# A change to a kernel

A Trainium2 kernel in Tile. Each change is traced through the code before it is run; then its result is given, and at the end why.

## The inputs

From the reference program:

~~~python
D_MODEL = 1024
BATCH = 1
SEQ = 256
DEPTH = 2
GRID_W = 64
CTX_LEN = 256
EPS = 1e-6
ROPE_THETA = 10000.0
ROT_DIM = 32
Q_BLOCK = 128
DA_HEADS = 6
DA_DIM = ROT_DIM
DA_VDIM = 2 * DA_DIM
DA_W = DA_HEADS * DA_VDIM
MLA_HEADS = 6
MLA_Q_RANK = 256
MLA_KV_RANK = 128
MLA_NOPE = 64
MLA_ROPE = ROT_DIM
MLA_VDIM = 64
MLA_W = MLA_HEADS * MLA_VDIM
HG_HEADS = 4
HG_KDIM = 128
HG_VDIM = 64
HG_CHUNK = 64
HG_KW = HG_HEADS * HG_KDIM
HG_VW = HG_HEADS * HG_VDIM
FORGET_FLOOR = 1e-30
D_MIX = DA_W + MLA_W + HG_VW
D_IN = 3 * DA_W + MLA_Q_RANK + MLA_KV_RANK + MLA_ROPE + 3 * HG_KW + 2 * HG_VW
D_FF = 4 * D_MODEL
N_MOD = 6
kernel_name = 'hybrid_parallel_group_dit_block'
_drawn_inputs = setup_inputs
def setup_inputs(seed: int = 0) -> dict:
    key = jax.random.key(seed)
    ks = jax.random.split(key, 24)
    f32 = jnp.float32
    def nrm(k, shape, scale):
        return jax.random.normal(k, shape, f32) * scale
    return {
        'x': nrm(ks[0], (BATCH, SEQ, D_MODEL), 1.0),
        'c': nrm(ks[1], (BATCH, D_MODEL), 1.0),
        'ctx': nrm(ks[2], (BATCH, CTX_LEN, D_MODEL), 1.0),
        'c_ctx': nrm(ks[3], (D_MODEL,), 1.0),
        'w_mod': nrm(ks[4], (DEPTH, D_MODEL, N_MOD * D_MODEL), 0.5 * D_MODEL ** -0.5),
        'b_mod': nrm(ks[5], (DEPTH, N_MOD * D_MODEL), 0.01),
        'g_mix': 1.0 + nrm(ks[6], (DEPTH, D_MODEL), 0.05),
        'g_mlp': 1.0 + nrm(ks[7], (DEPTH, D_MODEL), 0.05),
        'w_in': nrm(ks[8], (DEPTH, D_MODEL, D_IN), D_MODEL ** -0.5),
        'w_out': nrm(ks[9], (DEPTH, D_MIX, D_MODEL), D_MIX ** -0.5),
        'da_lambda': nrm(ks[10], (DEPTH, 4, DA_DIM), 0.1),
        'da_subln_g': 1.0 + nrm(ks[11], (DEPTH, DA_VDIM), 0.05),
        'mla_g_cq': 1.0 + nrm(ks[12], (DEPTH, MLA_Q_RANK), 0.05),
        'mla_g_ckv': 1.0 + nrm(ks[13], (DEPTH, MLA_KV_RANK), 0.05),
        'mla_w_uq': nrm(ks[14], (DEPTH, MLA_Q_RANK, MLA_HEADS * (MLA_NOPE + MLA_ROPE)), MLA_Q_RANK ** -0.5),
        'mla_w_ukv': nrm(ks[15], (DEPTH, MLA_KV_RANK, MLA_HEADS * (MLA_NOPE + MLA_VDIM)), MLA_KV_RANK ** -0.5),
        'hg_lower_bounds': 1.0 + nrm(ks[16], (2, DEPTH, HG_KW), 0.1),
        'hg_norm_g': 1.0 + nrm(ks[17], (DEPTH, HG_VDIM), 0.05),
        'w_ff1': nrm(ks[18], (DEPTH, D_MODEL, D_FF), D_MODEL ** -0.5),
        'w_ff2': nrm(ks[19], (DEPTH, D_FF, D_MODEL), D_FF ** -0.5),
        'g_final': 1.0 + nrm(ks[20], (D_MODEL,), 0.05),
    }
def setup_inputs(seed=0):
    import zlib
    import numpy as np
    out = dict(_drawn_inputs(seed))
    spreads = {}
    factors = {'g_mix': 3.174,
     'da_lambda': 5.566,
     'da_subln_g': 5.664,
     'mla_g_cq': 8.0,
     'mla_g_ckv': 8.0,
     'hg_lower_bounds': 8.0,
     'hg_norm_g': 8.0}
    for name, (base, spread) in spreads.items():
        noise = np.random.default_rng([zlib.crc32(name.encode()), seed]).standard_normal(out[name].shape)
        drawn = base * np.exp(spread * noise) if base else spread * noise
        out[name] = jnp.asarray(drawn.astype(out[name].dtype))
    for name, factor in factors.items():
        out[name] = (out[name] * factor).astype(out[name].dtype)
    return out
~~~

## The kernel

This version passes the check below. Parts that the changes do not touch are left out, as marked.

~~~python
import math
from contextlib import ExitStack
import numpy as np
import concourse.bass as bass
from concourse import mybir
from concourse._compat import with_exitstack
F32 = mybir.dt.float32
F32R = mybir.dt.float32r
I32 = mybir.dt.int32
U8 = mybir.dt.uint8
AF = mybir.ActivationFunctionType
ALU = mybir.AluOpType
AX = mybir.AxisListType
DM = 1024
NTOK = 512
KT = 8
DEPTH = 2
EPS = 1e-6
MAGIC = float(0x5F3759DF)
HALF_TURN = [8 * (i // 8 ^ 1) + i % 8 for i in range(32)]
C_DAQ, C_DAK, C_DAV, C_CQ, C_CKV, C_KR, C_HQ, C_HZF, C_HZB, C_HV = (
    0, 384, 768, 1152, 1408, 1536, 1568, 2080, 2592, 3104)
def mix(t, m, base, nblk, two):
    p = t.ap[0]
    return bass.AP(t.tensor, t.offset + base, [[p[0], p[1]], [2 * m, nblk], [two, 2], [1, m]])
def mixT(t, m, base, nblk, two):
    p = t.ap[0]
    return bass.AP(t.tensor, t.offset + base, [[p[0], p[1]], [2 * m, nblk], [two, 2], [0, m]])
@with_exitstack
def net(ctx: ExitStack, tc, x, c, cx, c_ctx, w_mod, b_mod, g_mix, g_mlp, w_in, w_out, da_lambda, da_subln_g,
# ... lines 31 to 33 left out
    V, S, G, PE = nc.vector, nc.scalar, nc.gpsimd, nc.tensor
    const = ctx.enter_context(tc.tile_pool(name="const", bufs=1))
    wp = ctx.enter_context(tc.tile_pool(name="wp", bufs=1))
    ap_ = ctx.enter_context(tc.tile_pool(name="act", bufs=1))
    pp = ctx.enter_context(tc.tile_pool(name="pp", bufs=1, space=bass.MemoryType.PSUM))
    def psum(tag, shape=(128, 512)):
        return pp.tile(list(shape), F32, tag=tag, name=tag, bufs={"mm": 4, "sc": 2, "tp": 2}[tag])
    ident = const.tile([128, 128], F32, name="ident")
    cosT = const.tile([128, 256], F32, name="cosT")
    sinT = const.tile([128, 256], F32, name="sinT")
    krc = const.tile([128, 2, 32], F32, name="krc")
    krs = const.tile([128, 2, 32], F32, name="krs")
    masks = const.tile([128, 5, 32], U8, name="masks")
    ones = const.tile([128, 128], F32, name="ones")
    V.memset(ones, 1.0)
    zero28 = const.tile([128, 28], F32, name="zero28")
    V.memset(zero28, 0.0)
    comb = const.tile([128, 2], F32, name="comb")
    halves = const.tile([128, 2], F32, name="halves")
# ... lines 53 to 55 left out
    xT = const.tile([128, KT, NTOK], F32, name="xT")
    csb = const.tile([128, 2, KT], F32, name="csb")
    scm = const.tile([128, KT, 32], F32, name="scm")
    sctx = ExitStack()
    st_ = sctx.enter_context(tc.tile_pool(name="start", bufs=1))
    vec1 = st_.tile([128, 128], F32, name="vec1")
    vec2 = st_.tile([64, 128], F32, name="vec2")
    vT1 = const.tile([128, 128], F32, name="vT1")
    vT2 = const.tile([128, 34], F32, name="vT2")
    S.dma_start(out=csb[:, 0, :], in_=c[0].rearrange("(p k) -> p k", k=KT))
    S.dma_start(out=csb[:, 1, :], in_=c_ctx.rearrange("(p k) -> p k", k=KT))
    nc.sync.dma_start(out=ident, in_=k_ident)
    warm = const.tile([128, 1], F32, name="warm")
    S.activation(out=warm, in_=zero28[:, 0:1], func=AF.Sigmoid)
    xraw = []
    for t in range(4):
        xr = wp.tile([128, 1024], F32, tag="raw", name="raw", bufs=4)
# ... lines 73 to 76 left out
    G.dma_start(out=vec1[0:96, :], in_=b_mod.rearrange("l (i p) -> (l i) p", p=128))
    G.dma_start(out=vec1[96:112, :], in_=g_mix.rearrange("l (i p) -> (l i) p", p=128))
    G.dma_start(out=vec1[112:128, :], in_=g_mlp.rearrange("l (i p) -> (l i) p", p=128))
    G.dma_start(out=vec2[0:8, :], in_=g_final.rearrange("(i p) -> i p", p=128))
    G.dma_start(out=vec2[8:24, :], in_=hg_lb.rearrange("a l (i p) -> (a l i) p", p=128))
    G.dma_start(out=vec2[24:28, :], in_=g_cq.rearrange("l (i p) -> (l i) p", p=128))
    G.dma_start(out=vec2[28:30, :], in_=g_ckv)
    for hf in range(2):
        G.dma_start(out=vec2[30:32, 64 * hf:64 * hf + 64], in_=da_subln_g)
        G.dma_start(out=vec2[32:34, 64 * hf:64 * hf + 64], in_=hg_norm_g)
    csg = const.tile([128, 2, KT], F32, name="csg")
    S.activation(out=csg, in_=csb, func=AF.Sigmoid)
    V.tensor_mul(out=scm[:, :, 0:2].rearrange("p k r -> p r k"), in0=csg, in1=csb)
    modT = [const.tile([128, 2, 48], F32, name=f"modT{l}") for l in range(DEPTH)]
    Gm = [const.tile([128, 2, 2, KT], F32, name=f"Gm{l}") for l in range(DEPTH)]
    def raw_tile():
        return wp.tile([128, 1024], F32, tag="raw", name="raw", bufs=4)
    low = []
    def wunit(W, r0, ks, ranges):
        n = sum(w for _, w in ranges)
        nk = len(ks)
        raw = raw_tile()[:, 0:nk * n].rearrange("p (k f) -> p k f", k=nk)
# ... lines 99 to 106 left out
        wh = wp.tile([128, 1024], F32R, tag="wh", name="wh", bufs=3)[:, 0:nk * n].rearrange("p (k f) -> p k f", k=nk)
        wl = wp.tile([128, 1024], F32R, tag="wl", name="wl", bufs=3)[:, 0:nk * n].rearrange("p (k f) -> p k f", k=nk)
        S.copy(out=wh, in_=raw)
        (low.pop() if low else V).tensor_sub(out=wl, in0=raw, in1=wh.bitcast(F32))
        return wh, wl
    def mm3(ps, lh, ll, rh, rl, start, stop):
        PE.matmul(ps, lh, rh, start=start, stop=False)
        PE.matmul(ps, lh, rl, start=False, stop=False)
        PE.matmul(ps, ll, rh, start=False, stop=stop)
    def lin_fm(W, r0, ranges, nk, rhs, T, evac, shift=None, mid=None, late=None, order=None, fine=False, units=()):
        ncol = sum(w for _, w in ranges)
        per = min(nk, 1024 // ncol)
# ... lines 119 to 122 left out
        def with_shift(k0, wh, wl):
            for k in range(per):
                for j, w in enumerate((wh, wl)):
                    PE.matmul(sps[0:32, 0:ncol], shift[:, k0 + k, :], w[:, k, :], start=(k0 + k + j == 0),
                              stop=(k0 + k + j == nk))
        def shift_cols():
            cps = psum("tp")
            for i in range(nt):
                PE.matmul(cps[:, 2 * i:2 * i + 2], sb[0:32, 128 * i:128 * i + 128], comb[0:32, :], start=True, stop=True)
            V.tensor_copy(out=scol[:, 0:nt, :], in_=cps[:, 0:2 * nt].rearrange("p (i r) -> p i r", r=2))
        for k0 in range(0, nk, per):
# ... lines 134 to 136 left out
            if shift and end:
                with_shift(k0, wh, wl)
                sb = ap_.tile([128, 512], F32, tag="fz", name="ssb", bufs=2)
                V.tensor_copy(out=sb[0:32, 0:ncol], in_=sps[0:32, 0:ncol])
                scol = ap_.tile([128, 4, 2], F32, tag="scol", name="scol", bufs=1)
# ... lines 142 to 189 left out
    def rstd_small(ss, n, dim, tagp="rs"):
        mh = ap_.tile([128, 8], F32, tag="rs_m", name="rs_m", bufs=2)[:, 0:n]
        y = ap_.tile([128, 8], F32, tag=tagp, name=tagp, bufs=4)[:, 0:n]
        t = ap_.tile([128, 8], F32, tag="rs_t", name="rs_t", bufs=2)[:, 0:n]
        V.tensor_scalar(out=mh, in0=ss, scalar1=1.0 / dim, scalar2=EPS, op0=ALU.mult, op1=ALU.add)
        V.tensor_scalar(out=y.bitcast(I32), in0=mh.bitcast(I32), scalar1=-0.5, scalar2=MAGIC, op0=ALU.mult, op1=ALU.add)
        for _ in range(3):
            V.scalar_tensor_tensor(out=t, in0=y, scalar=-0.5, in1=y, op0=ALU.mult, op1=ALU.mult)
            V.tensor_mul(out=t, in0=t, in1=mh)
            V.scalar_tensor_tensor(out=y, in0=t, scalar=1.5, in1=y, op0=ALU.add, op1=ALU.mult)
        return y
    def rows_to_bcast(ps, rstd, n):
        for i in range(n):
            dg = ap_.tile([128, 128], F32, tag="dg", name="dg", bufs=2)
            V.tensor_copy(out=dg, in_=rstd[:, i:i + 1].to_broadcast([128, 128]))
            PE.transpose(ps[:, 128 * i:128 * i + 128], dg, ident)
    def stats(accs, n):
        ps = psum("tp")
        for i in range(n):
            for j, a in enumerate(accs):
                PE.matmul(ps[:, i:i + 1], a[:, 128 * i:128 * i + 128], ones[:, 0:1], start=(j == 0),
                          stop=(j == len(accs) - 1))
        return ps[:, 0:n]
    acc_state = {}
    def sq_update(k, T0):
        T = NTOK - T0
        q = ap_.tile([128, 512], F32, tag="nacc" if k == 0 else "ntmp", name="nsq", bufs=1 if k == 0 else 2)
        S.activation(out=q[:, 0:T], in_=xT[:, k, T0:], func=AF.Square)
        if k == 0:
            acc_state["a"] = q
        elif k < KT - 1:
            a = acc_state["a"]
            V.tensor_add(out=a[:, 0:T], in0=a[:, 0:T], in1=q[:, 0:T])
        else:
            acc_state["b"] = q
    def big_tile(nm):
        return wp.tile([128, KT, NTOK], F32R, tag="h", name=nm, bufs=2)
    def streams_of(T0):
        return [(1, 0, 256), (0, 256, 512)] if T0 == 0 else [(0, 256, 512)]
    class Norm:
        def __init__(self, l, which, T0, hh, hl):
            self.l, self.which, self.T0, self.hh, self.hl = l, which, T0, hh, hl
            self.sh0 = 0 if which == 0 else 24
            self.done = set()
            self.streams = streams_of(T0)
        def shift(self):
            src = modT[self.l][:, :, self.sh0:self.sh0 + KT].rearrange("p r k -> p k r")
            if self.T0:
                a, b = self.hh[:, :, 254:256], self.hl[:, :, 254:256]
                S.copy(out=a, in_=src)
                V.tensor_sub(out=b, in0=src, in1=a.bitcast(F32))
                return None
            a = ap_.tile([128, KT, 32], F32R, tag="shs", name="shs", bufs=1)
            S.copy(out=a[:, :, 4:32], in_=zero28.unsqueeze(1).to_broadcast([128, KT, 28]))
            S.copy(out=a[:, :, 0:2], in_=src)
            V.tensor_sub(out=a[:, :, 2:4], in0=src, in1=a[:, :, 0:2].bitcast(F32))
            return a
        def gained(self, k):
            if k not in self.done:
                self.done.add(k)
                for r, a, b in self.streams:
                    g = Gm[self.l][:, self.which, r, k:k + 1]
                    S.activation(out=self.hh[:, k, a:b], in_=xT[:, k, a:b], func=AF.Copy, scale=g)
                    V.scalar_tensor_tensor(out=self.hl[:, k, a:b], in0=xT[:, k, a:b], scalar=g,
                                           in1=self.hh[:, k, a:b].bitcast(F32), op0=ALU.mult, op1=ALU.subtract)
            x0 = self.T0 - 2 if self.T0 else 0
            return self.hh[:, k, x0:], self.hl[:, k, x0:]
        def parts(self, k):
            return self.hh[:, k, self.T0:], self.hl[:, k, self.T0:]
        def stat(self):
            n = (NTOK - self.T0) // 128
            a = acc_state["a"]
            V.tensor_add(out=a[:, 0:128 * n], in0=a[:, 0:128 * n], in1=acc_state["b"][:, 0:128 * n])
            self.rstd = rstd_small(stats([a], n), n, DM)
        def bcast(self):
            n = (NTOK - self.T0) // 128
            ps = psum("tp")
            rows_to_bcast(ps, self.rstd, n)
            self.bc = ap_.tile([128, 512], F32, tag="nacc", name="bc", bufs=1)
            S.copy(out=self.bc[:, 0:128 * n], in_=ps[:, 0:128 * n])
        def apply(self, ps, c):
            T = NTOK - self.T0
            t = ap_.tile([128, 512], F32, tag="fz", name="fz", bufs=2)[:, 0:T]
            if self.T0:
                c = ap_.tile([128, 2], F32, tag="shc", name="shc", bufs=4)
                V.tensor_copy(out=c, in_=ps[:, 0:2])
                ps = ps[:, 2:T + 2]
            V.tensor_mul(out=t, in0=ps, in1=self.bc[:, 0:T])
            return t, c
        def full(self, k):
            T0, T = self.T0, NTOK - self.T0
            t = ap_.tile([128, 512], F32, tag="ntmp", name="nt", bufs=2)
            for r, a, b in self.streams:
# ... lines 283 to 291 left out
                V.scalar_tensor_tensor(out=self.hl[:, k, a:b], in0=ts, scalar=sh, in1=hh.bitcast(F32), op0=ALU.add,
                                       op1=ALU.subtract)
        def first(self, W, ranges, evac, whole=True):
            ev = evac
            if self.T0:
                ev = lambda i, ps: evac(i, ps, 0)
            def full(ks):
                for k in ks if whole else ():
                    self.full(k)
# ... lines 301 to 315 left out
    def mod_group(l, g):
        started.append(1)
        ps = psum("mm")
# ... lines 319 to 328 left out
        sb = ap_.tile([128, 512], F32, tag="nacc", name="modsb", bufs=1)
        V.tensor_copy(out=sb, in_=ps)
# ... lines 331 to 346 left out
    def mod_beside(l):
        room = big_tile("room").bitcast(F32)
        for sub in range(6):
# ... lines 350 to 366 left out
            sb = ap_.tile([128, 512], F32, tag="fz", name="modsb", bufs=2)
# ... lines 368 to 382 left out
    def drain(g):
        for _ in g:
            pass
    xss = st_.tile([128, 4], F32, name="xss")
    for t in range(4):
        xsq = st_.tile([128, 1024], F32, tag="xsq", name="xsq", bufs=2)
        S.activation(out=xsq, in_=xraw[t], func=AF.Square, accum_out=xss[:, t:t + 1])
# ... lines 390 to 397 left out
    V.tensor_copy(out=vT1, in_=tp[:, 0:128])
# ... lines 399 to 403 left out
    def first_part(n):
        for k in range(KT):
            raw = st_.tile([128, 2, 256], F32, tag="mraw", name="mraw", bufs=24)
# ... lines 407 to 411 left out
        sb = st_.tile([128, 128], F32, tag="psb", name="psb", bufs=2)
        V.tensor_copy(out=sb, in_=mps[:, 128 * n:128 * n + 128])
# ... lines 414 to 429 left out
    def zunit():
        zunits.append(wunit(w_in[0], 0, (2 * len(zunits), 2 * len(zunits) + 1), zr))
    def zsteps(n):
        for _ in range(n):
            next(zgen)
# ... lines 435 to 448 left out
    V.tensor_copy(out=vT2, in_=tp[:, 0:34])
    V.tensor_scalar(out=vT2[:, 24:28], in0=vT2[:, 24:28], scalar1=96 ** -0.5, scalar2=None, op0=ALU.mult)
    V.tensor_add(out=comb, in0=ident[:, 0:2], in1=ident[:, 2:4])
    for tl, src in ((cosT, k_cos), (sinT, k_sin), (krc, k_krc), (krs, k_krs)):
        nc.sync.dma_start(out=tl, in_=src)
    maskf = st_.tile([128, 5, 32], F32, name="maskf")
    nc.sync.dma_start(out=maskf, in_=k_mask)
    G.tensor_copy(out=masks, in_=maskf)
    neglam = const.tile([128, DEPTH], F32, name="neglam")
    lb1 = const.tile([128, 2, 4], F32, name="lb1")
    oml = const.tile([128, 2, 4], F32, name="oml")
    lam_init = [0.8 - 0.6 * math.exp(-0.3 * l) for l in range(DEPTH)]
    def lambdas_and_bounds(pool):
        lamv = pool.tile([128, DEPTH, 4, 32], F32, name="lamv")
        lp = pool.tile([128, DEPTH, 2, 32], F32, name="lp")
        ls = pool.tile([128, DEPTH, 2], F32, name="ls")
        lbt = pool.tile([128, 2, 2, 4], F32, name="lbt")
        lbm = pool.tile([128, 2, 4], F32, name="lbm")
        G.dma_start(out=lamv, in_=da_lambda.partition_broadcast(128))
        lv = lamv.rearrange("p l (a b) d -> p l a b d", b=2)
        V.tensor_mul(out=lp, in0=lv[:, :, :, 0, :], in1=lv[:, :, :, 1, :])
        V.tensor_reduce(out=ls, in_=lp, axis=AX.X, op=ALU.add)
        S.activation(out=ls, in_=ls, func=AF.Exp)
        V.tensor_sub(out=neglam, in0=ls[:, :, 1], in1=ls[:, :, 0])
# ... lines 473 to 477 left out
        V.tensor_max(out=lbm, in0=lbv[:, :, 0, :], in1=lbv[:, :, 1, :])
        for l in range(2):
            V.tensor_sub(out=lbt[:, :, l, :], in0=lbv[:, :, l, :], in1=lbm)
        S.activation(out=lbt, in_=lbt, func=AF.Exp)
        V.tensor_add(out=lbm, in0=lbt[:, :, 0, :], in1=lbt[:, :, 1, :])
        V.reciprocal(out=lbm, in_=lbm)
        for l in range(2):
            V.tensor_mul(out=lbt[:, :, l, :], in0=lbt[:, :, l, :], in1=lbm)
        V.tensor_add(out=lb1, in0=lbt[:, :, 0, :], in1=lbt[:, :, 1, :])
        V.tensor_sub(out=lb1, in0=lb1, in1=lbt[:, :, 0, :])
        V.tensor_scalar(out=oml, in0=lb1, scalar1=-1.0, scalar2=1.0, op0=ALU.mult, op1=ALU.add)
    sctx.close()
    def fill(n=1):
        while n > 0 and fillers:
            try:
                next(fillers[0])
                n -= 1
            except StopIteration:
                fillers.pop(0)
    def fill_end():
        if fillers and started:
            while started and fillers:
                fill(1)
    def fill_all():
        while fillers:
            fill(1)
    def layer(l):
        last = l == DEPTH - 1
        T0q = 256 if last else 0
        Tq = NTOK - T0q
# ... lines 508 to 511 left out
        lp_ = lctx.enter_context(tc.tile_pool(name=f"ly{l}", bufs=1))
        dap = lctx.enter_context(tc.tile_pool(name=f"da{l}", bufs=1))
        hp = hctx.enter_context(tc.tile_pool(name=f"hg{l}", bufs=1))
        NA = N0 if l == 0 else Norm(l, 0, 0, big_tile("hh"), big_tile("hl"))
# ... lines 516 to 519 left out
        def step(g):
            try:
                next(g)
                return True
            except StopIteration:
                return False
        hg_live = [True]
        def pump(gs, n):
            for _ in range(n):
                while gs and not step(gs[0]):
                    gs.pop(0)
        Fg = [hp.tile([128, 2, 2, 2, 2, 128], F32, name=f"Fg{g}") for g in range(2)]
        KE = [hp.tile([128, 2, 2, 2, 2, 128], F32, name=f"KE{g}") for g in range(2)]
        prs = [1] if last else [0, 1]
        pr0, qt0 = prs[0], qtiles[0]
        hq = [hp.tile([128, len(prs), 2, 2, 128], F32, name=f"hq{g}") for g in range(2)]
        hv = hp.tile([128, 4, 256], F32, name="hv")
        gt = hp.tile([128, nq, 256], F32, name="gt")
        obuf = lp_.tile([128, nq, 256], F32, name="obuf") if last else raw_tile().rearrange("p (t f) -> p t f", t=4)
# ... lines 539 to 561 left out
        def ev_first(i, ps, sp=None):
            ev_z(i // 2, 0)(i % 2, ps, sp)
        def ev_hq(g):
            def ev(i, ps):
                S.copy(out=hq[g][:, :, :, i, :], in_=ps.rearrange("p (r c t) -> p r c t", c=2, t=128))
            return ev
        def ev_hv(t, ps):
            S.copy(out=hv[:, t, :], in_=ps[:, 0:256])
            if t in qtiles:
                S.activation(out=gt[:, t - qt0, :], in_=ps[:, 256:512], func=AF.Sigmoid)
                V.tensor_mul(out=gt[:, t - qt0, :], in0=gt[:, t - qt0, :], in1=ps[:, 256:512])
        hgs = {}
        D = 512
        def hg_intra(g, pr):
# ... lines 576 to 594 left out
            if withq:
                qc = hq[g][:, pr - pr0].rearrange("p c h t -> p (c h) t")
                st["QP"] = QP = hp.tile([128, 2, 4, 128], F32, tag="QP", name="QP", bufs=2)
                NR = hp.tile([128, 4, 32], F32, tag="NR", name="NR", bufs=1)
                kd = hp.tile([128, 4, 128], F32, tag="Kt", name="kd", bufs=3)
# ... lines 600 to 604 left out
            for lv, m in enumerate((1, 2, 4, 8, 16, 32, 64)):
                nb = 64 // m
                if withq:
                    if m <= 16:
                        Kt = hp.tile([128, 4, 128], F32, tag="Kt", name="Kt", bufs=3)
                        S.copy(out=Kt.rearrange("p h (b t m) -> p (h b) t m", t=2, m=m), in_=mix(kc, m, 0, 4 * nb, m + D))
                        if m in (2, 8):
                            Qt = hp.tile([128, 4, 128], F32, tag="Kt", name="Qt", bufs=3)
# ... lines 613 to 638 left out
            if withq:
                st["AT"] = AT = hp.tile([128, 4, 128], F32, tag="AT", name="AT", bufs=1 if last else 2)
# ... lines 641 to 645 left out
        def hg_inter(g, pr, Sin):
            Sf, Sb = Sin
            up = psum("sc", (128, 2, 4, 64))
            for d in range(2):
# ... lines 650 to 654 left out
                kt = hp.tile([128, 4, 128], F32, tag="Kt", name="ktok", bufs=3)
# ... lines 656 to 662 left out
            def push(d, c, Sp):
                Sn = hp.tile([128, 2, 64], F32, tag=f"S{d}", name=f"S{d}", bufs=4)
                u = up[:, d, 2 * c:2 * c + 2, :]
                if Sp is None:
                    V.tensor_copy(out=Sn, in_=u)
                else:
                    V.tensor_mul(out=Sn, in0=Sp, in1=Fg[g][:, pr, d, c, :, 0:1].to_broadcast([128, 2, 64]))
                    V.tensor_add(out=Sn, in0=u, in1=Sn)
                return Sn
# ... lines 672 to 674 left out
            if pr in prs:
                QP, AT = hgs[g, pr]["QP"], hgs[g, pr]["AT"]
# ... lines 677 to 691 left out
        def hg_gate(pr):
            o = obuf[:, 2 * (pr - pr0):2 * (pr - pr0) + 2, :].rearrange("p c (h e) -> p (c h) e", h=4)
            sq = hp.tile([128, 8, 64], F32, tag="Kt", name="osq", bufs=3)
            ss = hp.tile([128, 8], F32, tag="oss", name="oss", bufs=2)
            S.activation(out=sq, in_=o, func=AF.Square)
            V.tensor_reduce(out=ss, in_=sq, axis=AX.X, op=ALU.add)
            r = rstd_small(ss, 8, 64)
            V.tensor_mul(out=o, in0=o, in1=r.unsqueeze(2).to_broadcast([128, 8, 64]))
            V.tensor_mul(out=o, in0=o, in1=gt[:, 2 * (pr - pr0):2 * (pr - pr0) + 2, :].rearrange("p c (h e) -> p (c h) e", h=4))
# ... lines 701 to 716 left out
        dav = dap.tile([128, 4, 384], F32, name="dav")
        krt = lp_.tile([128, 4, 32], F32, name="krt")
        def ev_dav(t, ps):
# ... lines 720 to 722 left out
            else:
                i = t - 2
                ks = dap.tile([128, 32], F32, tag="ks", name="ks", bufs=2)
# ... lines 726 to 728 left out
                t2 = dap.tile([128, 2, 2, 8], F32, tag="kt2", name="kt2", bufs=2)
# ... lines 730 to 733 left out
        def rope_evac(dst, ps, n, scale=1.0):
            if n > 256:
                S.activation(out=dst[:, 0:n - 256], in_=ps[:, 0:n - 256], func=AF.Copy, scale=scale)
            xr = dap.tile([128, 256], F32, tag="rx", name="rx", bufs=1)
            S.activation(out=xr, in_=ps[:, n - 256:n], func=AF.Copy, scale=scale)
            xs = dap.tile([128, 256], F32, tag="rs", name="rs", bufs=1)
            V.stream_shuffle(out=xs, in_=xr, mask=HALF_TURN)
            V.tensor_mul(out=xr, in0=xr, in1=cosT)
            V.tensor_mul(out=xs, in0=xs, in1=sinT)
            V.tensor_add(out=dst[:, n - 256:n], in0=xs, in1=xr)
        dsc = 32 ** -0.5
        DT = []
        daqk, dsplit, dstage = [], {}, {}
        def da_split(p):
            r = []
            for t, n, tag in zip(daqk[p], (Tq, 512), ("fz", "ntmp")):
                h = ap_.tile([128, 512], F32R, tag=tag, name="dah", bufs=2)[:, 0:n]
                b = t.bitcast(F32R)
                S.copy(out=h, in_=t)
                V.tensor_sub(out=b, in0=t, in1=h.bitcast(F32))
                r.append((h, b))
            dsplit[p] = r
        def da_stage(p, h):
            (qh, ql), (kh, kl) = dsplit[p]
            pool = dap if last else DT[0]
            Q3 = pool.tile([96, 2, Tq], F32R, tag="Q3", name="Q3", bufs=2)
            K3 = pool.tile([96, 2, 512], F32R, tag="K3", name="K3", bufs=2)
            for q, T, parts in ((nc.sync, Q3, (qh, ql, qh)), (G, K3, (kh, kh, kl))):
                for i, src in enumerate(parts):
                    for j in range(2):
                        r0 = 64 * h + 32 * j
                        q.dma_start(out=T[32 * i:32 * i + 32, j, :].bitcast(F32), in_=src[r0:r0 + 32, :].bitcast(F32))
            dstage[p, h] = (Q3, K3)
        class Step:
            after = post = own = C = None
        def spread(f, n, ft):
            F = ft[:, 0:64 * n].rearrange("p (n e) -> p n e", e=64)
            V.tensor_copy(out=F, in_=f.unsqueeze(2).to_broadcast([128, n, 64]))
            ps = psum("tp")
            for i in range(n // 2):
                PE.transpose(ps[:, 128 * i:128 * i + 128], ft[:, 128 * i:128 * i + 128], ident)
            return ps
        def turned(P, nk, pool, tag, cp):
            tp = psum("tp")
            for j in range(nk):
                PE.transpose(tp[:, 128 * j:128 * j + 128], P[:, 128 * j:128 * j + 128], ident)
            PT = pool.tile([128, 512], F32, tag=tag, name=tag, bufs=2)
            cp(out=PT[:, 0:128 * nk], in_=tp[:, 0:128 * nk])
            return PT
        def da_step(p, h, qi, qt, res):
# ... lines 784 to 786 left out
            W = 128 * nk
            q0 = 128 * qt - T0q
            def A():
                Q3, K3 = dstage[p, h]
                if "o" not in res:
                    res["o"] = DT[0].tile([128, Tq], F32, tag="oda", name="oda", bufs=2)
                    res["s"] = DT[0].tile([128, nq, 2], F32, tag="sda", name="sda", bufs=2)
                nb = DT[0].tile([128, 2], F32, tag="nb", name="nb", bufs=3)
                s1, cf = (DT[0].tile([128, 1], F32, tag=t, name=t, bufs=3) for t in ("s1", "cf"))
                s0 = res["s"][:, qi, h:h + 1]
                pss = []
                for cc in range(2):
                    ps = psum("mm")
                    PE.matmul(ps[:, 0:W], Q3[:, cc, q0:q0 + 128], K3[:, cc, 0:W], start=True, stop=True)
                    V.tensor_reduce(out=nb[:, cc:cc + 1], in_=ps[:, 0:W], axis=AX.X, op=ALU.max, negate=True)
                    pss.append(ps)
                P = []
# ... lines 804 to 812 left out
            def B():
                s.PT = turned(s.P, nk, DT[0], "PT", S.copy)
            s.A, s.B = A, B
            return s
        def da_post(p, o, sm):
# ... lines 818 to 821 left out
            for i in range(nq):
                PE.matmul(ss[:, 2 * i:2 * i + 2], sq[:, 128 * i:128 * i + 128], halves, start=True, stop=True)
            sv = sm.rearrange("p q h -> p (q h)")
            V.reciprocal(out=sv, in_=sv)
            t = DT[0].tile([128, 8], F32, tag="dss", name="dss", bufs=2)[:, 0:n]
# ... lines 827 to 829 left out
        def turn_y(k, o, sm, gain=None):
            n = 2 * nq
            V.tensor_mul(out=o, in0=spread(sm.rearrange("p q h -> p (q h)"), n, ptile("f"))[:, 0:Tq], in1=o)
            yh, yl = ydst['h'][:, k, T0q:], ydst['l'][:, k, T0q:]
            if gain is None:
                S.copy(out=yh, in_=o)
                V.tensor_sub(out=yl, in0=o, in1=yh.bitcast(F32))
            else:
                S.activation(out=yh, in_=o, func=AF.Copy, scale=gain)
                V.scalar_tensor_tensor(out=yl, in0=o, scalar=gain, in1=yh.bitcast(F32), op0=ALU.mult, op1=ALU.subtract)
        def da_steps():
            for p in range(3):
                res = {}
                for h in range(2):
                    for qi, qt in enumerate(qtiles):
                        s = da_step(p, h, qi, qt, res)
                        if p < 2 and h and qi in (0, nq - 1):
                            def after(p=p, h=int(qi == nq - 1)):
                                if h == 0:
                                    da_split(p + 1)
                                da_stage(p + 1, h)
                            s.after = after
                        if qi == nq - 1 and h:
                            s.post = [lambda p=p, res=res: da_post(p, res["o"], res["s"]), None, None,
                                      lambda p=p, res=res: turn_y(p, res["o"], res["s"], vT2[:, 30 + l:31 + l])]
                        yield s
        ydst = {}
        def emit_y(k, src, gain):
            tp = psum("tp")
            for i, qt in enumerate(qtiles):
                PE.transpose(tp[:, 128 * i:128 * i + 128], src(i, qt), ident)
            yh, yl = ydst['h'][:, k, T0q:], ydst['l'][:, k, T0q:]
            S.activation(out=yh, in_=tp[:, 0:Tq], func=AF.Copy, scale=gain)
            V.scalar_tensor_tensor(out=yl, in0=tp[:, 0:Tq], scalar=gain, in1=yh.bitcast(F32), op0=ALU.mult, op1=ALU.subtract)
        streams = [(0, 256, 512)] if last else [(1, 0, 256), (0, 256, 512)]
        def ev_res(gofs, k0, sq):
            def ev(i, ps):
                k = k0 + i
                for r, a, b in streams:
                    V.scalar_tensor_tensor(out=xT[:, k, a:b], in0=ps[:, a - T0q:b - T0q],
                                           scalar=modT[l][:, r, gofs + k:gofs + k + 1], in1=xT[:, k, a:b],
                                           op0=ALU.mult, op1=ALU.add)
                if sq:
                    sq_update(k, T0q)
            return ev
        def proj_out(k0, nk, ncol, sq):
            rhs_y = lambda k: (ydst['h'][:, k0 + k, T0q:], ydst['l'][:, k0 + k, T0q:])
            order = {8: ((0, 1), (3, 4), (6, 7), (5, 2)), 6: ((0, 1), (3, 4), (5, 2)), 2: None}[nk]
            for cc in range(DM // ncol):
                yield from lin_fm(w_out[l], 128 * k0, [(ncol * cc, ncol)], nk, rhs_y, Tq, ev_res(16, ncol // 128 * cc, sq),
                                  order=order)
        hgq, daq = [], []
        RH = (4 if last else 4) / 12288
        ckv = lp_.tile([128, 512], F32, tag="lat", name="ckv", bufs=3)
        cq = [lp_.tile([128, 512], F32, tag="lat", name="cq", bufs=3) for _ in range(2)]
        due = [0.0]
        def along(g):
            for cols in g:
                due[0] += cols * RH
                while due[0] >= 1.0:
                    due[0] -= 1.0
                    pump(hgq, 1)
        def ev_cq(i, ps):
            S.copy(out=cq[i][:, 0:Tq], in_=ps)
        def ev_ckv(i, ps):
            S.copy(out=ckv, in_=ps)
        def do_latents():
            for i in range(2):
                along(lin_fm(Wi, 0, [(C_CQ + 128 * i, 128)], KT, rhs_q, Tq, lambda _, ps, i=i: ev_cq(i, ps), fine=True))
            along(lin_fm(Wi, 0, [(C_CKV, 128)], KT, rhs_all, 512, ev_ckv, fine=True))
        def norm_latents():
            sq = ap_.tile([128, 512], F32, tag="ntmp", name="lsq", bufs=2)
# ... lines 902 to 906 left out
            sq2 = [ap_.tile([128, 512], F32, tag="ntmp", name="lsq", bufs=2) for _ in range(2)]
# ... lines 908 to 916 left out
        def do_pair(p):
            qT = dap.tile([128, Tq], F32, tag="daq", name="daq", bufs=3)
            kT = dap.tile([128, 512], F32, tag="dak", name="dak", bufs=3)
            along(lin_fm(Wi, 0, [(C_DAQ + 128 * p, 128)], KT, rhs_q, Tq, lambda i, ps: rope_evac(qT, ps, Tq, dsc), fine=True))
            along(lin_fm(Wi, 0, [(C_DAK + 128 * p, 128)], KT, rhs_all, 512, lambda i, ps: rope_evac(kT, ps, 512), fine=True))
            daqk.append((qT, kT))
            if p == 0:
                da_split(0)
                if last:
                    da_stage(0, 0)
                    da_stage(0, 1)
        def hg_out():
            ydst['h'], ydst['l'] = big_tile("yh"), big_tile("yl")
            for k in range(2):
                emit_y(6 + k, lambda i, qt: obuf[:, i, 128 * k:128 * k + 128], vT2[:, 32 + l:33 + l])
        if l == 0:
            first_ev.append(ev_first)
            drain(zgen)
        else:
            drain(NA.first(Wi, [(C_HZF, 256), (C_HZB, 256)], ev_first))
            do_latents()
        along(lin_fm(Wi, 0, [(C_HQ, 256)], KT, rhs_q, Tq, ev_hq(0), fine=True))
        hgq.append(hg_gen())
        along(lin_tm(Wi, [(C_HV, 512)], lhs_t, [0, 1, 2, 3], ev_hv, lambda t: 512 if t in qtiles else 256))
        have.add("hv")
        for d, c0 in ((0, C_HZF), (1, C_HZB)):
            along(lin_fm(Wi, 0, [(c0 + 256, 256)], KT, rhs_all, 512, ev_z(d, 1), fine=True))
        along(lin_fm(Wi, 0, [(C_HQ + 256, 256)], KT, rhs_q, Tq, ev_hq(1), fine=True))
        have.add("g1")
        along(lin_tm(Wi, [(C_DAV, 384), (C_KR, 32)], lhs_t, [0, 1, 2, 3], ev_dav, None))
# ... lines 947 to 955 left out
        mp = mctx.enter_context(tc.tile_pool(name=f"mla{l}", bufs=1))
        DT.append(mctx.enter_context(tc.tile_pool(name=f"dt{l}", bufs=1)))
# ... lines 958 to 960 left out
        def split(src, shape, nm):
            a = mp.tile(shape, F32R, name=nm + "h")
            b = mp.tile(shape, F32R, name=nm + "l")
            return a, b
        if last:
            ukh, ukl = split(None, [128, 768], "uk")
        else:
            ukh = wp.tile([128, 1024], F32R, tag="wh", name="ukh", bufs=3)[:, 0:768]
            ukl = wp.tile([128, 1024], F32R, tag="wl", name="ukl", bufs=3)[:, 0:768]
        uqh, uql = split(None, [128, 2, 576], "uq")
        for i in range(2):
            raw = raw_tile()[:, 0:576]
            nc.sync.dma_start(out=raw, in_=w_uq[l, 128 * i:128 * i + 128, :])
            S.copy(out=uqh[:, i, :], in_=raw)
            V.tensor_sub(out=uql[:, i, :], in0=raw, in1=uqh[:, i, :].bitcast(F32))
        raw = raw_tile()[:, 0:768]
        nc.sync.dma_start(out=raw, in_=w_ukv[l])
        S.copy(out=ukh, in_=raw)
        V.tensor_sub(out=ukl, in0=raw, in1=ukh.bitcast(F32))
        ckh = mp.tile([128, 512], F32R, name="ckh")
        ckl = mp.tile([128, 512], F32R, name="ckl")
        S.copy(out=ckh, in_=ckv)
        V.tensor_sub(out=ckl, in0=ckv, in1=ckh.bitcast(F32))
        cqh = mp.tile([128, 2, Tq], F32R, name="cqh")
        cql = []
        for i in range(2):
            cql.append(lp_.tile([128, 512], F32R, tag="lat", name="cql", bufs=3))
            S.copy(out=cqh[:, i, 0:Tq], in_=cq[i][:, 0:Tq])
            V.tensor_sub(out=cql[i][:, 0:Tq], in0=cq[i][:, 0:Tq], in1=cqh[:, i, 0:Tq].bitcast(F32))
        do_pair(2)
        hg_out()
        if last:
            OMB = 2
            def ptile(cc):
                return DT[0].tile([128, 512], F32, tag=f"P{cc}", name="P", bufs=1 if cc == "f" else 2)
        else:
            OMB = 1
            spare = [wp.tile([128, 1024], F32, tag=t, name="spare", bufs=3) for t in ("wh", "wl")]
            turns = {0: [DT[0].tile([128, 512], F32, name=f"P{i}") for i in range(2)],
                     1: [spare[0][:, 0:512], spare[0][:, 512:1024]], "f": [spare[1][:, 0:512], spare[1][:, 512:1024]]}
            def ptile(cc):
                turns[cc].append(turns[cc].pop(0))
                return turns[cc][0]
        kp = psum("sc")
        for t in range(4):
            PE.matmul(kp[64:96, 128 * t:128 * t + 128], krt[:, t, :], ident, start=True, stop=True, tile_position=(0, 64))
        NKB = 2
        kbufs = [mp.tile([96, 512], F32, name="mk0"), lp_.tile([128, 512], F32, tag="lat", name="mk1", bufs=3)[0:96, :]]
        for kb in kbufs:
            S.copy(out=kb[64:96, :], in_=kp[64:96, :])
        def mla_head(hd, n):
            kb = kbufs[n % NKB]
            ps = psum("mm")
            mm3(ps[0:64, :], ukh[:, 128 * hd:128 * hd + 64], ukl[:, 128 * hd:128 * hd + 64], ckh, ckl, True, True)
            S.copy(out=kb[0:64, :], in_=ps[0:64, :])
            ps = psum("mm")
            cs = slice(96 * hd, 96 * hd + 96)
            for i in range(2):
                mm3(ps[0:96, 0:Tq], uqh[:, i, cs], uql[:, i, cs], cqh[:, i, 0:Tq], cql[i][:, 0:Tq], i == 0, i == 1)
            qb = mp.tile([96, Tq], F32, tag="mq", name="mq", bufs=2)
            S.copy(out=qb[:, 0:Tq], in_=ps[0:96, 0:Tq])
            x0 = Tq - 256
            t2 = mp.tile([96, 256], F32, tag="mt2", name="mt2", bufs=2)
            V.stream_shuffle(out=t2[64:96, :], in_=qb[64:96, x0:Tq], mask=HALF_TURN)
            G.tensor_mul(out=t2[64:96, :], in0=t2[64:96, :], in1=sinT[64:96, :])
            G.tensor_mul(out=qb[64:96, x0:Tq], in0=qb[64:96, x0:Tq], in1=cosT[64:96, :])
            G.tensor_add(out=qb[64:96, x0:Tq], in0=qb[64:96, x0:Tq], in1=t2[64:96, :])
            return kb, qb
        heads = {1: mla_head(1, 0)}
        mv = mp.tile([128, 4, 384], F32, name="mv")
        uvh = ukh.rearrange("p (h e) -> p h e", h=6)[:, :, 64:128]
        uvl = ukl.rearrange("p (h e) -> p h e", h=6)[:, :, 64:128]
        for t in range(4):
            ps = psum("mm")
            ts = slice(128 * t, 128 * t + 128)
            pv = ps[:, 0:384].rearrange("p (h e) -> p h e", h=6)
            PE.matmul(pv, ckh[:, ts], uvh, start=True, stop=False)
            PE.matmul(pv, ckh[:, ts], uvl, start=False, stop=False)
            PE.matmul(pv, ckl[:, ts], uvh, start=False, stop=True)
            S.copy(out=mv[:, t, :], in_=ps[:, 0:384])
        def mla_step(p, h, qi, qt, res):
            s = Step()
            hd = 2 * p + h
            nk = 2 if qt < 2 else 4
            W = 128 * nk
            q0 = 128 * qt - T0q
            def A():
                kb, qb = heads[hd]
                if "o" not in res:
                    res["o"] = mp.tile([128, Tq], F32, tag="om", name="om", bufs=OMB)
                    res["s"] = mp.tile([128, nq, 2], F32, tag="smm", name="smm", bufs=2)
                nb = mp.tile([128, 1], F32, tag="mnb", name="mnb", bufs=3)
                ps = psum("sc")
                PE.matmul(ps[:, 0:W], qb[:, q0:q0 + 128], kb[:, 0:W], start=True, stop=True)
                V.tensor_reduce(out=nb, in_=ps[:, 0:W], axis=AX.X, op=ALU.max, negate=True)
                s.P = mp.tile([128, 512], F32, tag="mP", name="mP", bufs=2)
                S.activation(out=s.P[:, 0:W], in_=ps[:, 0:W], func=AF.Exp, bias=nb, accum_out=res["s"][:, qi, h:h + 1])
            def B():
                s.PT = turned(s.P, nk, mp, "mPT", S.copy if (last and qi or qi == 0) else V.tensor_copy)
            def C():
                d = s.mate
                op = psum("sc")
                for j in range(nk):
                    js = slice(128 * j, 128 * j + 128)
                    for PT, v, c, r in ((d.PT, dav, 2 * p + 1 - h, 1 - h), (s.PT, mv, hd, h)):
                        PE.matmul(op[64 * r:64 * r + 64, 0:128], v[:, j, 64 * c:64 * c + 64], PT[:, js], start=(j == 0),
                                  stop=(j == nk - 1), tile_position=(0, 64 * r))
                for r, o in ((1 - h, d.res["o"]), (h, res["o"])):
                    S.copy(out=o[64 * r:64 * r + 64, q0:q0 + 128], in_=op[64 * r:64 * r + 64, 0:128])
            s.A, s.B, s.C = A, B, C
            return s
        def mla_steps():
            order = [1, 0, 3, 2, 5, 4]
            for p in range(3):
                res = {}
                for h in (1, 0):
                    for qi, qt in enumerate(qtiles):
                        s = mla_step(p, h, qi, qt, res)
                        n = 2 * p + 1 - h
                        if qi == nq // 2 and n < 5:
                            s.after = lambda n=n: heads.update({order[n + 1]: mla_head(order[n + 1], n + 1)})
                        if qi == nq - 1 and h == 0:
                            s.own = [lambda p=p, res=res: (V.reciprocal(out=res["s"], in_=res["s"]),
                                                            turn_y(3 + p, res["o"], res["s"]))]
                        yield s
# ... lines 1086 to 1094 left out
        beside = [proj_out(6, 2, 256, False)] if last else []
        final = proj_out(0, 6 if last else KT, 512, True)
        late = []
        for i in range(len(steps) + 4):
# ... lines 1099 to 1104 left out
            if i < len(steps):
                steps[i].A()
                if steps[i].after:
                    steps[i].after()
            if 0 <= i - 3 < len(steps):
                if steps[i - 3].C:
# ... lines 1111 to 1127 left out
        with tc.tile_pool(name=f"mlp{l}", bufs=1) as fp:
            NM = Norm(l, 1, T0q, fp.tile([128, KT, 512], F32R, name="mhh"), fp.tile([128, KT, 512], F32R, name="mhl"))
            drain(final)
            beside = None if last else mod_beside(1)
            def run(g):
                for _ in g:
                    if beside:
                        next(beside, None)
            for grp in range(2):
                hid = {}
                def ev_ff(j0):
                    def ev(i, ps, sp=None):
                        a = fp.tile([128, Tq], F32R, tag="fa", name="fa", bufs=16)
                        b = fp.tile([128, Tq], F32R, tag="fb", name="fb", bufs=16)
                        if sp is None:
                            t = ap_.tile([128, 512], F32, tag="ntmp", name="fr", bufs=2)
                            S.activation(out=t[:, 0:Tq], in_=ps, func=AF.Relu)
                        else:
                            t, c = NM.apply(ps, sp)
                            for r, x0, x1 in streams:
                                tt = t[:, x0 - T0q:x1 - T0q]
                                S.activation(out=tt, in_=tt, func=AF.Relu, bias=c[:, r:r + 1])
                        V.tensor_mul(out=t[:, 0:Tq], in0=t[:, 0:Tq], in1=t[:, 0:Tq])
# ... lines 1151 to 1156 left out
                for cc in range(0 if grp else 2, 8):
                    ev = ev_ff(2 * cc)
                    if last:
                        run(lin_fm(w_ff1[l], 0, [(2048 * grp + 256 * cc, 256)], KT, NM.gained, Tq + 2,
                                   lambda i, ps: ev(i, ps, 0)))
                    else:
                        run(lin_fm(w_ff1[l], 0, [(2048 * grp + 256 * cc, 256)], KT, NM.parts, Tq, ev))
                rhs_f = lambda k: (hid[k][0][:, 0:Tq], hid[k][1][:, 0:Tq])
                for cc in range(4):
                    g = lin_fm(w_ff2[l], 2048 * grp, [(256 * cc, 256)], 16, rhs_f, Tq, ev_res(40, 2 * cc, grp == 1))
                    if last and grp and cc == 3:
                        step(g)
                        step(g)
                        obs = [fp.tile([128, 1024], F32, name=f"ob{t}") for t in range(2)]
# ... lines 1171 to 1177 left out
    def final_rows(ks, obs):
        for k in ks:
            S.activation(out=xT[:, k, 256:], in_=xT[:, k, 256:], func=AF.Copy, scale=vT2[:, k:k + 1])
        for t in range(2):
            for k in ks:
                h = t, k // 4
                if h not in turned_x:
                    turned_x[h] = psum("mm" if k // 4 else "sc")
                PE.transpose(turned_x[h][:, 128 * (k % 4):128 * (k % 4) + 128], xT[:, k, 256 + 128 * t:384 + 128 * t], ident)
        if ks[0] == 0:
            for t in range(2):
                (V.tensor_copy, S.copy)[t](out=obs[t][:, 0:512], in_=turned_x[t, 0])
    def final_norm(obs):
        ss = stats([acc_state["a"], acc_state["b"]], 2)
        r = rstd_small(ss, 2, DM)
        final_rows(range(6, 8), obs)
        for t, q in enumerate((nc.sync, nc.scalar)):
            V.tensor_scalar(out=obs[t][:, 0:512], in0=obs[t][:, 0:512], scalar1=r[:, t:t + 1], scalar2=None, op0=ALU.mult)
            S.activation(out=obs[t][:, 512:1024], in_=turned_x[t, 1], func=AF.Copy, scale=r[:, t:t + 1])
            for hf in range(2):
                q.dma_start(out=out[0, 128 * t:128 * t + 128, 512 * hf:512 * hf + 512], in_=obs[t][:, 512 * hf:512 * hf + 512])
# ... lines 1199 to 1202 left out
def constants():
# ... lines 1204 to 1214 left out
    return {
        "k_ident": np.eye(128, dtype=f32),
        "k_cos": np.tile(cos32.T, (4, 1)).copy(),
        "k_sin": np.tile(sgn.T, (4, 1)).copy(),
# ... lines 1219 to 1222 left out
_INS = ['x', 'c', 'ctx', 'c_ctx', 'w_mod', 'b_mod', 'g_mix', 'g_mlp', 'w_in', 'w_out', 'da_lambda', 'da_subln_g',
        'mla_g_cq', 'mla_g_ckv', 'mla_w_uq', 'mla_w_ukv', 'hg_lower_bounds', 'hg_norm_g', 'w_ff1', 'w_ff2', 'g_final']
_OUTS = [((1, 256, 1024), 'float32')]
def kernel(**inputs):
# ... lines 1227 to 1234 left out
    for name in _INS + list(consts):
        a = _np.ascontiguousarray(inputs[name] if name in inputs else consts[name])
        arrays[f"in_{name}_dram"] = a
        args.append(nc.dram_tensor(f"in_{name}_dram", a.shape, _mybir.dt.from_np(a.dtype), kind="ExternalInput").ap())
    for i, (shape, dtype) in enumerate(_OUTS):
        dt = _mybir.dt.from_np(_np.dtype(dtype))
        args.append(nc.dram_tensor(f"out_{i}_dram", shape, dt, kind="ExternalOutput").ap())
# ... lines 1242 to 1247 left out
~~~

## The check

Each version is built for the chip and then run in the instruction-level simulator with its race detector on. The run must end, and the outputs must be finite and agree with the reference within bounds. A version can fail by a data race, a semaphore race, a deadlock, NaN or inf, wrong values, a read of memory that it has not written, or a refusal by the build. The simulator fills memory that was never written with NaN and refuses most reads of bytes that still belong to an earlier tile. Tile gives a tile its slot at its first write; tiles of one tag take their slots in the order in which the code first writes them, while other ready work may be reordered; a deadlock over slots is found when the kernel is built. The race detector takes semaphore waits and drains, with what follows from them, as order. Queue order serves between TensorE's matmuls and transposes, except in the row-tile case below; on another engine it does not order a compute instruction's write after an earlier compute instruction's read, whatever the distance. It also counts as data races, when nothing orders them, two engines on one PSUM bank and 32-partition quadrant, reads included; two matmuls from different row tiles of one tiling mode into one bank and quadrant; and two Pool instructions in which different Q7 cores both read or both write the same 16 partitions, the cores being counted from each operand's start partition. A wait on an engine's compute instruction covers its earlier compute instructions. Most reads of SBUF or PSUM bytes last written under another tensor's name are refused, padding included.

## Change 1, to the kernel above

~~~diff
--- before.py
+++ after.py
@@ -970,11 +970,16 @@
         uqh, uql = split(None, [128, 2, 576], "uq")
         for i in range(2):
             raw = raw_tile()[:, 0:576]
-            nc.sync.dma_start(out=raw, in_=w_uq[l, 128 * i:128 * i + 128, :])
+            rv = raw.rearrange("p (n f) -> p n f", n=3)
+            wv = w_uq[l, 128 * i:128 * i + 128, :].rearrange("p (n f) -> p n f", n=3)
+            for o, a, b in ((0, 0, 96), (96, 160, 192), (128, 96, 160)):
+                nc.sync.dma_start(out=rv[:, :, o:o + b - a], in_=wv[:, :, a:b])
             S.copy(out=uqh[:, i, :], in_=raw)
             V.tensor_sub(out=uql[:, i, :], in0=raw, in1=uqh[:, i, :].bitcast(F32))
         raw = raw_tile()[:, 0:768]
-        nc.sync.dma_start(out=raw, in_=w_ukv[l])
+        wv = w_ukv[l].rearrange("p (h f) -> p h f", h=6)
+        for o in (0, 384):
+            nc.sync.dma_start(out=raw[:, o:o + 384].rearrange("p (h f) -> p h f", h=6), in_=wv[:, :, o // 6:o // 6 + 64])
         S.copy(out=ukh, in_=raw)
         V.tensor_sub(out=ukl, in0=raw, in1=ukh.bitcast(F32))
         ckh = mp.tile([128, 512], F32R, name="ckh")
@@ -1002,38 +1007,47 @@
                 turns[cc].append(turns[cc].pop(0))
                 return turns[cc][0]
         kp = psum("sc")
-        for t in range(4):
-            PE.matmul(kp[64:96, 128 * t:128 * t + 128], krt[:, t, :], ident, start=True, stop=True, tile_position=(0, 64))
-        NKB = 2
-        kbufs = [mp.tile([96, 512], F32, name="mk0"), lp_.tile([128, 512], F32, tag="lat", name="mk1", bufs=3)[0:96, :]]
-        for kb in kbufs:
-            S.copy(out=kb[64:96, :], in_=kp[64:96, :])
-        def mla_head(hd, n):
-            kb = kbufs[n % NKB]
+        for r in (64, 32):
+            for t in range(4):
+                PE.matmul(kp[r:r + 32, 128 * t:128 * t + 128], krt[:, t, :], ident, start=True, stop=True, tile_position=(0, r))
+        kbufs = [[mp.tile([128, 512], F32, name="mk0"), lp_.tile([128, 512], F32, tag="lat", name="mk1", bufs=3)],
+                 [mp.tile([128, 512], F32, name=f"mk{n}") for n in (2, 3)]]
+        for n in range(2):
+            S.copy(out=kbufs[n][0][64:96, :], in_=kp[64:96, :])
+            S.copy(out=kbufs[n][1][32:64, :], in_=kp[32:64, :])
+            V.memset(kbufs[n][1][0:32, :], 0.0)
+        def mla_keys(p):
+            ke, ko = kbufs[p % 2]
+            cs = slice(128 * p, 128 * p + 128)
             ps = psum("mm")
-            mm3(ps[0:64, :], ukh[:, 128 * hd:128 * hd + 64], ukl[:, 128 * hd:128 * hd + 64], ckh, ckl, True, True)
-            S.copy(out=kb[0:64, :], in_=ps[0:64, :])
+            mm3(ps, ukh[:, cs], ukl[:, cs], ckh, ckl, True, True)
+            S.copy(out=ko[64:128, :], in_=ps[64:128, :])
+            S.copy(out=ke[0:64, :], in_=ps[0:64, :])
+        def mla_head(hd):
+            p, odd = hd // 2, hd % 2
+            n, r = (128, 32) if odd else (96, 64)
             ps = psum("mm")
-            cs = slice(96 * hd, 96 * hd + 96)
+            cs = slice(192 * p + 64 * odd, 192 * p + 64 * odd + n)
             for i in range(2):
-                mm3(ps[0:96, 0:Tq], uqh[:, i, cs], uql[:, i, cs], cqh[:, i, 0:Tq], cql[i][:, 0:Tq], i == 0, i == 1)
-            qb = mp.tile([96, Tq], F32, tag="mq", name="mq", bufs=2)
-            S.copy(out=qb[:, 0:Tq], in_=ps[0:96, 0:Tq])
+                mm3(ps[0:n, 0:Tq], uqh[:, i, cs], uql[:, i, cs], cqh[:, i, 0:Tq], cql[i][:, 0:Tq], i == 0, i == 1)
+            qb = mp.tile([128, Tq], F32, tag="mq", name="mq", bufs=2)
+            S.copy(out=qb[0:n, 0:Tq], in_=ps[0:n, 0:Tq])
             x0 = Tq - 256
-            t2 = mp.tile([96, 256], F32, tag="mt2", name="mt2", bufs=2)
-            V.stream_shuffle(out=t2[64:96, :], in_=qb[64:96, x0:Tq], mask=HALF_TURN)
-            G.tensor_mul(out=t2[64:96, :], in0=t2[64:96, :], in1=sinT[64:96, :])
-            G.tensor_mul(out=qb[64:96, x0:Tq], in0=qb[64:96, x0:Tq], in1=cosT[64:96, :])
-            G.tensor_add(out=qb[64:96, x0:Tq], in0=qb[64:96, x0:Tq], in1=t2[64:96, :])
-            return kb, qb
-        heads = {1: mla_head(1, 0)}
+            t2 = mp.tile([128, 256], F32, tag="mt2", name="mt2", bufs=2)
+            rs = slice(r, r + 32)
+            V.stream_shuffle(out=t2[rs, :], in_=qb[rs, x0:Tq], mask=HALF_TURN)
+            G.tensor_mul(out=t2[rs, :], in0=t2[rs, :], in1=sinT[rs, :])
+            G.tensor_mul(out=qb[rs, x0:Tq], in0=qb[rs, x0:Tq], in1=cosT[rs, :])
+            G.tensor_add(out=qb[rs, x0:Tq], in0=qb[rs, x0:Tq], in1=t2[rs, :])
+            return kbufs[p % 2][odd][0:n, :], qb[0:n, :]
+        mla_keys(0)
+        heads = {1: mla_head(1)}
         mv = mp.tile([128, 4, 384], F32, name="mv")
-        uvh = ukh.rearrange("p (h e) -> p h e", h=6)[:, :, 64:128]
-        uvl = ukl.rearrange("p (h e) -> p h e", h=6)[:, :, 64:128]
+        uvh, uvl = ukh[:, 384:768], ukl[:, 384:768]
         for t in range(4):
             ps = psum("mm")
             ts = slice(128 * t, 128 * t + 128)
-            pv = ps[:, 0:384].rearrange("p (h e) -> p h e", h=6)
+            pv = ps[:, 0:384]
             PE.matmul(pv, ckh[:, ts], uvh, start=True, stop=False)
             PE.matmul(pv, ckh[:, ts], uvl, start=False, stop=False)
             PE.matmul(pv, ckl[:, ts], uvh, start=False, stop=True)
@@ -1078,7 +1092,11 @@
                         s = mla_step(p, h, qi, qt, res)
                         n = 2 * p + 1 - h
                         if qi == nq // 2 and n < 5:
-                            s.after = lambda n=n: heads.update({order[n + 1]: mla_head(order[n + 1], n + 1)})
+                            def after(n=n):
+                                if n % 2:
+                                    mla_keys(n // 2 + 1)
+                                heads[order[n + 1]] = mla_head(order[n + 1])
+                            s.after = after
                         if qi == nq - 1 and h == 0:
                             s.own = [lambda p=p, res=res: (V.reciprocal(out=res["s"], in_=res["s"]),
                                                             turn_y(3 + p, res["o"], res["s"]))]
~~~

### Trace

1. Hunks, in order.
 - w_uq load: three strided DMAs per `i` into `raw` (tag "raw"), columns permuted per head pair.
 - w_ukv load: two DMAs, keys of all heads to 0:384, values to 384:768.
 - `kp` (tag "sc"): rows 64:96 and now 32:64. `kbufs` becomes 2×2 tiles: "mk0", the "lat" tile, and new mp tiles "mk2", "mk3". A memset covers rows 0:32 of the odd ones.
 - `mla_keys(p)`: one [128,512] product on "mm" per pair. `mla_head(hd)`: n = 96 or 128 rows, rope at 64 or 32. "mq" and "mt2" become 128 partitions high.
 - `uvh`, `uvl`, `pv` become plain slices.
 - `after` calls `mla_keys` on odd n.

2. Query columns. A pair has 192 columns: even nope 0:64, even rope 64:96, odd nope 96:160, odd rope 160:192. The triples (0,0,96), (96,160,192), (128,96,160) write 0:96, 96:128 and 128:192. All 576 columns are therefore written before `S.copy(out=uqh[:, i, :], in_=raw)`. Both sides of each DMA are [128, 3, 96], [128, 3, 32] or [128, 3, 64]. The last dimension is contiguous and dim 0 holds the partitions.

3. Key and value columns. For o = 0 the source is 0:64 of each head, and for o = 384 it is `o // 6` = 64, so 64:128. Together they write 768 columns. `ukh[:, 384:768]` is then v in (head, e) order, which is the order in which `mv` is read at `64 * c`. Agreement holds.

4. Does the odd head's dot product still hold? For hd = 1, `cs` = 64:192: rows 0:32 are even rope, 32:64 odd rope, 64:128 odd nope. The key tile has zero in 0:32 from `V.memset`, krope in 32:64 from `kp[32:64]`, and nope in 64:128 from `S.copy(out=ko[64:128, :], in_=ps[64:128, :])`. The foreign rows multiply zeros and are finite. For hd = 2, `cs` = 192:288, rows 0:96, nope then rope. For hd = 5, `cs` = 448:576, the end of the 576 columns. Values agree.

5. Rope tables at 32:64: `k_cos` and `k_sin` are `np.tile(..., (4, 1))` of 32 rows, so every quadrant holds the same rows. The shuffle stays within one quadrant. Each GpSimd instruction has all its operands on the same 32 partitions and stays off PSUM.

6. PSUM of `kp`: r = 64 and r = 32 write separate quadrants of one bank at row tile 0. The PSUM page of the Trainium skill makes the `first_mm` clear reach only the quadrants written, so neither group clears the other. Each matmul is also a complete group. `mla_keys` uses one bank, with start on its first product and stop on its last. No new PSUM tag appears.

7. Key buffer reuse. `mla_keys(0)` writes pair 0. At n = 1 `mla_keys(1)` writes `kbufs[1]`, and at n = 3 `mla_keys(2)` writes `kbufs[0]`. Pair 0's scores were all emitted before pair 1's, so Tile records write-after-read on tracked tiles. Order [1,0,3,2,5,4] gives heads 3 and 5 their keys before their use. "lat": cq0, cq1, ckv, cql0, cql1, mk1 is the former sequence, so no slot cycle is added. Rows 96:128 of `ke` are unwritten, but the returned slice is `[0:96]`.

8. Space. "mk2" and "mk3" cost 2 × 2048 = 4096 B per partition in both layers. Taller "mq", "mt2" and "mk0" cost nothing more, since an allocation reserves its bytes on all partitions. Is there room? Visible tiles, small ones rounded up to 32 B:
 - const: xT 16384; ident, ones, vT1 1536; cosT, sinT 2048; krc, krs 512; masks 160; scm 1024; modT, Gm 1024; zero28 128; vT2 160; csb, csg 128; comb, halves, warm, neglam, lb1, oml 192. Sum 23296.
 - wp: raw 16384, wh 12288, wl 12288, h 32768. Sum 73728.
 - act: fz 4096, ntmp 4096, nacc 2048, shs 1024, dg 1024, rs tiles 256, scol 32, shc 128. Sum 12704.
 Common total: 109728.

9. Layer 0 in the MLA phase, with the hg pool taken as closed (the closing line is left out).
 - ly 6656 (lat 6144, krt 512).
 - da 20992: dav 6144, daq 6144, dak 6144, rx and rs 2048, ks and kt2 512.
 - mla before: uq 9216, ck 4096, cqh 4096, mk0 2048, mq 4096, mt2 2048, mv 6144, om 2048, mP 4096, mPT 4096, small 160 = 42144; after, 46240.
 - dt: Q3 8192, K3 8192, oda 4096, PT 4096, P0/P1 4096, small 416 = 29088.
 Total 212704 against about 208 KiB. Only about 100 B remain, so this layer alone would just fit on its visible tiles.

10. Layer 1 (Tq = 256, nq = 2).
 - ly: 6656 + obuf 2048 = 8704.
 - da: dav 6144, daq 3072, dak 6144, rx/rs 2048, ks/kt2 512, and here also Q3 4096 and K3 8192 (`pool = dap if last`) = 30208.
 - mla: uk 6144, uq 9216, ck 4096, cqh 2048, mk0 2048, mq 2048, mt2 2048, mv 6144, om 2048, mP 4096, mPT 4096, small 160 = 44192; with mk2 and mk3, 48288.
 - dt: oda 2048, PT 4096, `P{cc}` for 0 and 1 with two buffers each 8192, "Pf" 2048, small 416 = 16800.
 Total: 109728 + 8704 + 30208 + 48288 + 16800 = 213728 B.

11. The SBUF page of the Trainium skill gives 224 − 16 ≈ 208 KiB usable, 212992 B. Layer 1 was at 209632 B and fitted; now it exceeds the limit by about 900 B. Could the rounding be the cause? Without it the small tiles shrink by roughly 0.6 KiB, which still leaves an excess. Hidden tiles can only add. The calls to `ptile(0)` and `ptile(1)` sit in the left-out part of `da_step`; the `cc` loop and the keys of `turns` point to both being used. The builder setup in `kernel` is also left out, so a different scratch size there cannot be excluded.

12. Does the passing code contradict this limit? Layer 0's hg phase: 137376 + Fg 16384 + KE 16384 + hq 8192 + hv 4096 + gt 4096 + QP 8192 + NR 512 + Kt 6144 + AT 4096 + S 4096 + oss 64 = 209632 B. Its mlp phase: 109728 + 98304 = 208032 B. Both lie under 212992 and neither shows a larger limit.

13. Weighing: layout, rope, PSUM and ordering all hold. The one fault found is the two added 2 KiB key tiles in layer 1, where visible allocations pass 208 KiB. It would be met at build, before any simulation. Forecast: the build refuses the kernel for lack of SBUF space, with some doubt left by the unseen setup and the narrow margin.

Verdict before the run: the build refuses it (chance of passing: 30 in 100).

### Result

The version was refused by the build.

~~~text
ValueError: Not enough space for pool "dt0" with 30.03125 kb per partition, max_allocated=0 in MemoryType.SB. There was 28.53125 kb per partition left
  Pool allocated at kernel.py:957
  line 1261, in kernel: net(tc, *args)
~~~

## Trying a fix

The message concerns layer 0: pool "dt0" needs 30.03125 kb per partition and 28.53125 kb are left, so 1.5 kb are missing. Pool mla0 is entered before it. There the change adds "mk2" and "mk3", 512 fp32 each, together 4 kb; without them 32.53125 kb would be left, 2.5 kb to spare. Step 9 therefore errs in letting layer 0 fit, though step 13 blames the right tiles. Removing one tile would leave 0.5 kb in layer 0, but steps 9 and 10 put layer 1 1024 B higher, so it would likely still fail. A repair has to remove both. One buffer pair suffices if `mla_keys(p + 1)` comes after the last `A` of pair p's even head; at `qi == nq // 2`, layer 0 still has `qi` 3 to score with the old keys.

~~~diff
--- before.py
+++ after.py
@@ -1011,12 +1011,10 @@
             for t in range(4):
                 PE.matmul(kp[r:r + 32, 128 * t:128 * t + 128], krt[:, t, :], ident, start=True, stop=True, tile_position=(0, r))
-        kbufs = [[mp.tile([128, 512], F32, name="mk0"), lp_.tile([128, 512], F32, tag="lat", name="mk1", bufs=3)],
-                 [mp.tile([128, 512], F32, name=f"mk{n}") for n in (2, 3)]]
-        for n in range(2):
-            S.copy(out=kbufs[n][0][64:96, :], in_=kp[64:96, :])
-            S.copy(out=kbufs[n][1][32:64, :], in_=kp[32:64, :])
-            V.memset(kbufs[n][1][0:32, :], 0.0)
+        kbufs = [mp.tile([128, 512], F32, name="mk0"), lp_.tile([128, 512], F32, tag="lat", name="mk1", bufs=3)]
+        S.copy(out=kbufs[0][64:96, :], in_=kp[64:96, :])
+        S.copy(out=kbufs[1][32:64, :], in_=kp[32:64, :])
+        V.memset(kbufs[1][0:32, :], 0.0)
         def mla_keys(p):
-            ke, ko = kbufs[p % 2]
+            ke, ko = kbufs
             cs = slice(128 * p, 128 * p + 128)
             ps = psum("mm")
@@ -1040,5 +1038,5 @@
             G.tensor_mul(out=qb[rs, x0:Tq], in0=qb[rs, x0:Tq], in1=cosT[rs, :])
             G.tensor_add(out=qb[rs, x0:Tq], in0=qb[rs, x0:Tq], in1=t2[rs, :])
-            return kbufs[p % 2][odd][0:n, :], qb[0:n, :]
+            return kbufs[odd][0:n, :], qb[0:n, :]
         mla_keys(0)
         heads = {1: mla_head(1)}
@@ -1092,5 +1090,5 @@
                         s = mla_step(p, h, qi, qt, res)
                         n = 2 * p + 1 - h
-                        if qi == nq // 2 and n < 5:
+                        if qi == (nq - 1 if n % 2 else nq // 2) and n < 5:
                             def after(n=n):
                                 if n % 2:
~~~

Both layers return to the SBUF total of the passing version: the taller tiles reserve no more bytes, and "mk2" and "mk3" are gone. The pair product remains. At odd n the hook now runs after the last score with the old keys is emitted, so Tile orders the overwrite after those reads; layer 1 already ran it there, since nq // 2 equals nq - 1. The remaining risk is a fault that the build refusal hid, in the row layout or in slot order. Chance of passing: 86 in 100.

The patched version passed the check.

The run confirms that the patch, not run on a chip, cures the shortage, and that the pair layout holds. It gives up double-buffered keys, and layer 0's odd-n hook runs a step later. "A repair has to remove both" was not shown. For layer 0 one tile is enough, since 2048 B exceed 1536 B. For layer 1 step 10's 213728 B would become 211680 B, about 1,100 B under about 212,800 B, but left-out lines may allocate more than that, so the printed code does not settle it.

## Why change 1 failed

The deciding rule is the message's own: a pool must fit in the bytes left per partition while the pools entered before it stay open. The SBUF page of the Trainium skill gives the limit of about 208 KiB. Before the change the two key buffers were "mk0" and the "lat" tile "mk1", the latter in a slot that layer's `lp_` pool held anyway. That left layer 0 with 2560 B to spare; "mk2" and "mk3" take 4096 B, so "dt0" is 1536 B short.

On a chip. The build refuses this version, so no program exists and nothing reaches a chip.

The trace in hindsight. The forecast of a refusal for lack of SBUF was right. Steps 8 and 11 led to it, though the message names another layer than steps 11 and 13 do.
Step 9 falls short: its dt sum of 29088 B is 30752 B in the message, 1664 B more. Its margin of about 100 B holds for the tiles it counts alone; layer 0 did not fit. What step 9 counts ahead of dt0 is 183616 B, against 183776 B implied by 212992 − 29216, so the message agrees with the assumed limit to within 160 B.
Step 13 is false in placing "The one fault found" in layer 1; layer 0 is met first. Layer 1's excess of about 900 B recounts, but no run reached it.

To carry over. When a change adds tiles to a pool that stays open with others, add up every layer's open pools in bytes. Where tile-allocating code is left out, treat a visible margin of a few hundred bytes as no evidence of a fit.
